# A change to a kernel

A Trainium2 kernel in Tile. Each change is traced through the code before it is run; then its result is given, and at the end why.

## The inputs

From the reference program:

~~~python
D_MODEL = 2048
BATCH = 1
SEQ = 256
DEPTH = 2
A_HEAD_DIM = 128
A_WIDTH = D_MODEL // 2
A_HEADS = A_WIDTH // A_HEAD_DIM
DILATED_BRANCHES = ((128, 1), (512, 4), (2048, 16))
BAND_BLOCK = 128
B_CHANNELS = D_MODEL - A_WIDTH
CONV_WIDTH = 31
C_HEADS = 4
C_V_WIDTH = D_MODEL
C_V_DIM = C_V_WIDTH // C_HEADS
C_QK_DIM = C_V_DIM // 2
C_QK_WIDTH = C_HEADS * C_QK_DIM
C_CHUNK = 64
FFN_HIDDEN = 4 * D_MODEL
DEEPNORM_ALPHA = (2 * DEPTH) ** 0.25
DEEPNORM_BETA = (8 * DEPTH) ** -0.25
LN_EPS = 1e-5
N_EVEN = (DEPTH + 1) // 2
N_ODD = DEPTH // 2
EVEN_IN_WIDTH = 3 * A_WIDTH + 2 * B_CHANNELS
ODD_IN_WIDTH = 2 * C_QK_WIDTH + 2 * C_V_WIDTH + 2 * C_HEADS
kernel_name = "dilated_conv_mlstm_deepnorm_hybrid"
_drawn_inputs = setup_inputs
def setup_inputs(seed: int = 0) -> dict:
    key = jax.random.key(seed)
    ks = iter(jax.random.split(key, 32))
    def nrm(shape, scale):
        return scale * jax.random.normal(next(ks), shape, jnp.float32)
    D = D_MODEL
    x = nrm((BATCH, SEQ, D), 1.0)
    even_col = jnp.ones((EVEN_IN_WIDTH,), jnp.float32).at[2 * A_WIDTH:3 * A_WIDTH].set(DEEPNORM_BETA)
    even_w_in = nrm((N_EVEN, D, EVEN_IN_WIDTH), D ** -0.5) * even_col
    even_conv_w = nrm((N_EVEN, CONV_WIDTH, B_CHANNELS), CONV_WIDTH ** -0.5)
    even_conv_b = nrm((N_EVEN, B_CHANNELS), 0.02)
    even_conv_ln_g = 1.0 + nrm((N_EVEN, B_CHANNELS), 0.05)
    even_conv_ln_b = nrm((N_EVEN, B_CHANNELS), 0.02)
    even_w_out = nrm((N_EVEN, D, D), D ** -0.5 * DEEPNORM_BETA)
    odd_col = jnp.ones((ODD_IN_WIDTH,), jnp.float32).at[2 * C_QK_WIDTH:2 * C_QK_WIDTH + C_V_WIDTH].set(DEEPNORM_BETA)
    odd_w_in = nrm((N_ODD, D, ODD_IN_WIDTH), D ** -0.5) * odd_col
    odd_igate_b = nrm((N_ODD, C_HEADS), 0.1)
    odd_fgate_b = jnp.linspace(3.0, 6.0, C_HEADS, dtype=jnp.float32)[None, :] + nrm((N_ODD, C_HEADS), 0.1)
    odd_norm_g = 1.0 + nrm((N_ODD, C_V_WIDTH), 0.05)
    odd_w_out = nrm((N_ODD, C_V_WIDTH, D), C_V_WIDTH ** -0.5 * DEEPNORM_BETA)
    mix_ln_g = 1.0 + nrm((DEPTH, D), 0.05)
    mix_ln_b = nrm((DEPTH, D), 0.02)
    ffn_w1 = nrm((DEPTH, D, FFN_HIDDEN), D ** -0.5 * DEEPNORM_BETA)
    ffn_w2 = nrm((DEPTH, FFN_HIDDEN, D), FFN_HIDDEN ** -0.5 * DEEPNORM_BETA)
    ffn_ln_g = 1.0 + nrm((DEPTH, D), 0.05)
    ffn_ln_b = nrm((DEPTH, D), 0.02)
    return {"x": x, "even_w_in": even_w_in, "even_conv_w": even_conv_w, "even_conv_b": even_conv_b,
            "even_conv_ln_g": even_conv_ln_g, "even_conv_ln_b": even_conv_ln_b, "even_w_out": even_w_out,
            "odd_w_in": odd_w_in, "odd_igate_b": odd_igate_b, "odd_fgate_b": odd_fgate_b,
            "odd_norm_g": odd_norm_g, "odd_w_out": odd_w_out, "mix_ln_g": mix_ln_g, "mix_ln_b": mix_ln_b,
            "ffn_w1": ffn_w1, "ffn_w2": ffn_w2, "ffn_ln_g": ffn_ln_g, "ffn_ln_b": ffn_ln_b}
def setup_inputs(seed=0):
    import zlib
    import numpy as np
    out = dict(_drawn_inputs(seed))
    spreads = {}
    factors = {'even_conv_b': 8.0,
     'even_conv_ln_g': 6.087,
     'even_conv_ln_b': 8.0,
     'odd_igate_b': 64.0,
     'odd_norm_g': 6.064}
    for name, (base, spread) in spreads.items():
        noise = np.random.default_rng([zlib.crc32(name.encode()), seed]).standard_normal(out[name].shape)
        drawn = base * np.exp(spread * noise) if base else spread * noise
        out[name] = __import__('jax').numpy.asarray(drawn.astype(out[name].dtype))
    for name, factor in factors.items():
        out[name] = (out[name] * factor).astype(out[name].dtype)
    return out
~~~

## The kernel

This version passes the check below.

~~~python
import math
from contextlib import ExitStack
import numpy as np
import concourse.bass as bass
import concourse.tile as tile
from concourse import mybir
from concourse._compat import with_exitstack
FT = mybir.dt.float32
FR = mybir.dt.float32r
I32 = mybir.dt.int32
AF = mybir.ActivationFunctionType
OP = mybir.AluOpType
D = 2048
T = 256
KT = D // 128
DEPTH = 2
ALPHA = float((2 * DEPTH) ** 0.25)
EPS = 1e-5
HID = 4 * D
TAPS = 31
NH = 8
EQ = float(128 ** -0.5)
NBUF = 8
XBUF = 4
RAWBUF = 4
SKEW = 6
HOLD = 4
MAGIC = float(0x5F3759DF - 0x00400000)
TAP_RATE = 1.72
GATE_AT = [64 * (k // 4) + 8 * (k % 4) for k in range(KT)]
GW = 64 * 3 + 24 + 128
class Group:
    def __init__(self, name, w, base, act, pairs):
        self.name, self.w, self.base, self.act, self.pairs = name, w, base, act, pairs
def stage_order(items, head, tail):
    n, d, order = len(items), SKEW, []
    lo = 0
    if head:
        lo = 8
        order += [(t, 0) for t in items[:d]]
        for i in range(lo - d):
            order += [(items[i], 1), (items[d + i], 0)]
        order += [(t, 1) for t in items[lo - d:lo]]
    hi = n - d if tail else n
    order += [(t, tb) for t in items[lo:hi] for tb in (0, 1)]
    return order + [(t, tb) for tb in (0, 1) for t in items[hi:]]
@with_exitstack
def trunk_kernel(ctx, tc, a, out):
    nc = tc.nc
    V, A, PE, SY = nc.vector, nc.scalar, nc.tensor, nc.sync
    const = ctx.enter_context(tc.tile_pool(name="const", bufs=1, side="left"))
    acts = ctx.enter_context(tc.tile_pool(name="acts", bufs=1, side="left"))
    wraw = ctx.enter_context(tc.tile_pool(name="wraw", bufs=RAWBUF, side="left"))
    wsplit = ctx.enter_context(tc.tile_pool(name="wsplit", bufs=NBUF, side="left"))
    stat = ctx.enter_context(tc.tile_pool(name="stat", bufs=4, side="left"))
    psum = ctx.enter_context(tc.tile_pool(name="psum", bufs=2, space=bass.MemoryType.PSUM))
    ctx.enter_context(tc.manual_schedule())
    act = {}
    for n in "AB":
        act[n] = (acts.tile([128, KT, T], FR, name=f"act{n}h"), acts.tile([128, KT, T], FR, name=f"act{n}l"))
    ident = const.tile([128, 128], FT, name="ident")
    ones = const.tile([128, 128], FT, name="ones")
    eps = const.tile([128, 2], FT, name="eps")
    groups = []
    for i, n in enumerate(("u0", "u1", "u2", "u3", "v0", "k0", "q0", "k1", "q1", "v1")):
        groups.append(Group("E" + n, "we_in", i * 8, "A", [(2 * j, 2 * j + 1) for j in range(8)]))
    for half in range(2):
        for n in range(4):
            groups.append(Group(f"EO{half}{n}", "we_out", (half * 4 + n) * 4, "B",
                                [(8 * half + 2 * j, 8 * half + 2 * j + 1) for j in range(4)]))
    full = [(2 * j, 2 * j + 1) for j in range(8)]
    def ffn(layer):
        for c in range(4):
            for n in range(4):
                groups.append(Group(f"F{layer}u{c}{n}", f"w1_{layer}", (c * 4 + n) * 8, "A", full))
            for n in range(4):
                groups.append(Group(f"F{layer}d{c}{n}", f"w2_{layer}", (c * 4 + n) * 8, "B", full))
    ffn(0)
    for i, n in enumerate(("k0", "q0", "v0", "v1", "o0", "o1", "k1", "q1", "v2", "v3", "o2", "o3")):
        groups.append(Group("D" + n, "wo_in", i * 8, "A", full))
    for n in range(4):
        groups.append(Group(f"DO{n}", "wo_out", n * 8, "B", full))
    ffn(1)
    tiles, stages = [], {}
    for g in groups:
        for i in range(len(g.pairs)):
            key = {"E": 0, "F0": 1, "D": 2, "F1": 3}[g.name[:1] if g.name[0] != "F" else g.name[:2]]
            stages.setdefault(key, []).append((g, len(tiles), i))
            tiles.append((g.w, g.base + i))
    steps = []
    for key in range(4):
        steps += stage_order(stages[key], key > 0, True)
    units = []
    last, first_use, start, end, when, seen = {}, {}, {}, {}, {}, {}
    for u, ((g, j, i), tb) in enumerate(steps):
        k = seen.get((g.name, tb), 0)
        seen[g.name, tb] = k + 1
        units.append((g, j, g.pairs[i], tb, k == 0, k == len(g.pairs) - 1))
        start.setdefault(g.name, u)
        first_use.setdefault(j, u)
        last[j] = when[g.name, i, tb] = end[g.name, tb] = u
    hold = set()
    tasks = {}
    def at(u, f, *args):
        tasks.setdefault(u, []).append((f, args))
    raws, hl = {}, {}
    state = {"raw": 0, "split": 0}
    extra = {"pool": None}
    slots = {"base": [], "extra": []}
    def load_one():
        j = state["raw"]
        if j < len(tiles):
            w, i = tiles[j]
            raws[j] = wraw.tile([128, 1024], FT, name="raw")
            if j == 0:
                for c in (slice(0, 512), slice(512, 1024)):
                    SY.dma_start(raws[j][:, c], a[w][i][:, c])
            else:
                SY.dma_start(raws[j], a[w][i])
            state["raw"] += 1
    def split_one(u):
        j = state["split"]
        if j == len(tiles) or (u in hold and first_use[j] > u + HOLD):
            return
        for k, pool, n in (("extra", extra["pool"], XBUF), ("base", wsplit, NBUF)):
            if pool is None:
                continue
            while slots[k] and last[slots[k][0]] < u:
                slots[k].pop(0)
            if len(slots[k]) < n:
                slots[k].append(j)
                break
        else:
            return
        r = raws.pop(j)
        h = pool.tile([128, 1024], FR, name="wh")
        l = pool.tile([128, 1024], FR, name="wl")
        for c in (slice(0, 512), slice(512, 1024)) if j == 0 else (slice(0, 1024),):
            A.activation(h[:, c], r[:, c], AF.Copy)
            V.tensor_tensor(l[:, c], r[:, c], h.bitcast(FT)[:, c], op=OP.subtract)
        hl[j] = (h, l)
        state["split"] += 1
        load_one()
    def open_extra():
        extra["s"] = ExitStack()
        extra["pool"] = extra["s"].enter_context(tc.tile_pool(name="wsplit2", bufs=XBUF, side="right"))
    def stop_extra():
        extra["pool"] = None
    def close_extra():
        extra["s"].close()
        slots["extra"].clear()
    def to_act(name, kt, tp, cols, src=None):
        h, l = act[name]
        A.activation(h[:, kt, cols], tp, AF.Copy)
        V.tensor_tensor(l[:, kt, cols], tp, h.bitcast(FT)[:, kt, cols], op=OP.subtract)
    def transpose4(src, width=4):
        tp = psum.tile([128, 512], FT, name="tp")
        for i in range(width):
            PE.transpose(tp[:, i * 128:(i + 1) * 128], src[:, i * 128:(i + 1) * 128], ident)
        return tp
    def rsqrt(v, n, pool, shape, tag):
        nh = pool.tile(shape, FT, name=tag + "nh")
        yi = pool.tile(shape, I32, name=tag + "yi")
        y = pool.tile(shape, FT, name=tag + "y")
        t = pool.tile(shape, FT, name=tag + "t")
        V.tensor_scalar(nh, v, EPS, -0.5, op0=OP.add, op1=OP.mult)
        V.tensor_scalar(yi, nh.bitcast(I32), 0x7FFFFFFF, 1, op0=OP.bitwise_and, op1=OP.logical_shift_right)
        V.tensor_scalar(y.bitcast(I32), yi, -1.0, MAGIC, op0=OP.mult, op1=OP.add)
        for _ in range(3):
            if n == 1:
                V.scalar_tensor_tensor(t, y, nh, y, op0=OP.mult, op1=OP.mult)
            else:
                V.tensor_tensor(t, y, y, op=OP.mult)
                V.tensor_tensor(t, t, nh, op=OP.mult)
            V.scalar_tensor_tensor(y, t, 1.5, y, op0=OP.add, op1=OP.mult)
        return y
    xh, xl = act["A"]
    def load_x(i):
        r = wraw.tile([128, 1024], FT, name="raw")
        for c in (slice(0, 512), slice(512, 1024)) if i == 0 else (slice(0, 1024),):
            SY.dma_start(r[:, c], a["xt"][i][:, c])
        return r
    def split_x(i, r):
        n = 2 if i == 0 else 4
        for k in range(0, 4, n):
            s = slice(4 * i + k, 4 * i + k + n)
            r3 = r[:, k * T:(k + n) * T].rearrange("p (k t) -> p k t", t=T)
            A.activation(xh[:, s, :], r3, AF.Copy)
            V.tensor_tensor(xl[:, s, :], r3, xh.bitcast(FT)[:, s, :], op=OP.subtract)
    r = load_x(0)
    load_one()
    split_x(0, r)
    for i in range(1, 4):
        r = load_x(i)
        split_one(0)
        load_one()
        split_x(i, r)
        split_one(0)
    while state["raw"] < state["split"] + RAWBUF:
        load_one()
    SY.dma_start(ident, a["ident"])
    V.memset(ones, 1.0 / 1024.0)
    V.memset(eps, EPS)
    def warm(f):
        A.activation(eps[:, 1:2], eps[:, 0:1], f)
    cstack = ctx.enter_context(ExitStack())
    conv_p = cstack.enter_context(tc.tile_pool(name="convp", bufs=1, side="left"))
    astack = ExitStack()
    att_p = astack.enter_context(tc.tile_pool(name="attp", bufs=1, side="right"))
    box = {}
    PAD = TAPS - 1
    hT = conv_p.tile([128, 8, PAD + T], FT, name="hT")
    cv = conv_p.tile([128, 8, T], FT, name="cv")
    cpar = conv_p.tile([128, 8, TAPS + 3], FT, name="cpar")
    def even_consts():
        SY.dma_start(cpar, a["cpar"])
        V.memset(hT[:, :, 0:PAD], 0.0)
    at(0, even_consts)
    def glu(acc, i, tb):
        sg = conv_p.tile([128, 256], FT, name="c1", bufs=4)
        gl = conv_p.tile([128, 256], FT, name="c2", bufs=4)
        A.activation(sg, acc[:, 256:], AF.Sigmoid)
        V.tensor_tensor(gl, acc[:, :256], sg, op=OP.mult)
        box["glu", i, tb] = gl
    def glu_t(i, tb):
        tp = transpose4(box.pop(("glu", i, tb)), 2)
        A.activation(hT[:, 2 * i:2 * i + 2, PAD + tb * 128:PAD + (tb + 1) * 128],
                     tp[:, :256].rearrange("p (c t) -> p c t", t=128), AF.Copy)
    def tap(ct, k):
        w = cpar[:, ct, k:k + 1]
        if k == 0:
            V.tensor_scalar(cv[:, ct, :], hT[:, ct, 0:T], w, cpar[:, ct, TAPS:TAPS + 1],
                            op0=OP.mult, op1=OP.add)
        else:
            V.scalar_tensor_tensor(cv[:, ct, :], hT[:, ct, k:k + T], w, cv[:, ct, :],
                                   op0=OP.mult, op1=OP.add)
    posts = {}
    for i in range(4):
        posts[f"Eu{i}"] = lambda acc, tb, u, i=i: (at(u + 1, glu, acc, i, tb), at(u + 7, glu_t, i, tb))
    pos = 0.0
    for i in range(4):
        pos = max(pos, end[f"Eu{i}", 1] + 9)
        for k in range(TAPS):
            for ct in (2 * i, 2 * i + 1):
                at(int(pos), tap, ct, k)
                pos += 1.0 / TAP_RATE
    conv_end = int(pos) + 1
    def conv_mean(lo, hi):
        if lo == 0:
            box["cm"] = psum.tile([128, 512], FT, name="sd")
        for ct in range(lo, hi):
            PE.matmul(box["cm"][:, :T], ones, cv[:, ct, :], start=ct == 0, stop=ct == 7)
    def conv_center(ct):
        V.tensor_tensor(cv[:, ct, :], cv[:, ct, :], box["cm"][:, :T], op=OP.subtract)
        sq = conv_p.tile([128, T], FT, name="c1", bufs=4)
        A.activation(sq, cv[:, ct, :], AF.Square)
        box["sq", ct] = sq
    def conv_var(ct):
        if ct == 0:
            box["cvar"] = psum.tile([128, 512], FT, name="sd")
        PE.matmul(box["cvar"][:, :T], ones, box.pop(("sq", ct)), start=ct == 0, stop=ct == 7)
    def conv_rstd():
        box["crs"] = rsqrt(box.pop("cvar")[:, :T], 0, conv_p, [128, T], "c")
    def conv_norm(ct):
        dn = conv_p.tile([128, T], FT, name="c2", bufs=4)
        V.tensor_tensor(dn, cv[:, ct, :], box["crs"], op=OP.mult)
        box["cz", ct] = dn
    def conv_silu(ct):
        dn = box["cz", ct]
        A.activation(dn, dn, AF.Silu, scale=cpar[:, ct, TAPS + 1:TAPS + 2], bias=cpar[:, ct, TAPS + 2:TAPS + 3])
        A.activation(act["B"][0][:, 8 + ct, :], dn, AF.Copy)
    def conv_low(ct):
        dn = box.pop(("cz", ct))
        h, l = act["B"]
        V.tensor_tensor(l[:, 8 + ct, :], dn, h.bitcast(FT)[:, 8 + ct, :], op=OP.subtract)
    u = conv_end + 1
    at(min(u, max(u - 3, start["EO00"] + 5)), conv_mean, 0, 6)
    at(u, conv_mean, 6, 8)
    at(u + 1, warm, AF.Silu)
    for ct in range(8):
        at(u + 2 + ct // 2, conv_center, ct)
        at(u + 4 + ct // 2, conv_var, ct)
    at(u + 9, conv_rstd)
    for ct in range(8):
        at(u + 12 + ct, conv_norm, ct)
        at(u + 13 + ct, conv_silu, ct)
        at(u + 14 + ct, conv_low, ct)
    conv_done = u + 26
    assert u + 18 <= start["EO10"], (conv_end, u, start["EO10"])
    qT, kT, vv = {}, {}, {}
    def evac(acc, key, tb, scale):
        s = att_p.tile([128, 512], FT, name="stg", bufs=2)
        A.activation(s, acc, AF.Copy, scale=scale)
        box["stg", key, tb] = s
    def evac_t(key, tb, store, pool, tag):
        tp = transpose4(box.pop(("stg", key, tb)))
        if tb == 0:
            store[key] = pool.tile([128, 4, T], FT, name=tag)
        A.activation(store[key][:, :, tb * 128:(tb + 1) * 128], tp.rearrange("p (c t) -> p c t", t=128), AF.Copy)
    def v_evac(acc, key, tb, pool, store, bufs):
        if tb == 0:
            store[key] = pool.tile([128, 2, 512], FT, name="vv", bufs=bufs)
        A.activation(store[key][:, tb, :], acc, AF.Copy)
    for i in range(2):
        posts[f"Eq{i}"] = lambda acc, tb, u, i=i: (at(u + 1, evac, acc, ("q", i), tb, EQ),
                                                   at(u + 4, evac_t, ("q", i), tb, qT, att_p, "qT"))
        posts[f"Ek{i}"] = lambda acc, tb, u, i=i: (at(u + 1, evac, acc, ("k", i), tb, 1.0),
                                                   at(u + 5, evac_t, ("k", i), tb, kT, att_p, "kT"))
        posts[f"Ev{i}"] = lambda acc, tb, u, i=i: at(u + 1, v_evac, acc, i, tb, att_p, vv, 2)
    def bias_load(h):
        b = att_p.tile([128, 384], FT, name="bias", bufs=3)
        SY.dma_start(b, a["abias"][h])
        box["bias", h] = b
    def scores(h):
        i, j = divmod(h, 4)
        q, k = qT["q", i], kT["k", i]
        s = psum.tile([128, 512], FT, name="sd")
        PE.matmul(s[:, 0:128], q[:, j, 0:128], k[:, j, 0:128], start=True, stop=True)
        PE.matmul(s[:, 128:384], q[:, j, 128:256], k[:, j, 0:256], start=True, stop=True)
        b = box.pop(("bias", h))
        p = att_p.tile([128, 384], FT, name="P", bufs=4)
        nm = stat.tile([128, 2], FT, name="nm")
        sm = stat.tile([128, 2], FT, name="sm")
        rs = stat.tile([128, 2], FT, name="rs")
        for tb, c in ((0, slice(0, 128)), (1, slice(128, 384))):
            V.tensor_tensor_reduce(out=p[:, c], in0=s[:, c], in1=b[:, c], scale=-1.0, scalar=3.0e38,
                                   op0=OP.add, op1=OP.min, accum_out=nm[:, tb:tb + 1])
        for tb, c in ((0, slice(0, 128)), (1, slice(128, 384))):
            A.activation(p[:, c], p[:, c], AF.Exp, scale=-1.0, bias=nm[:, tb:tb + 1], accum_out=sm[:, tb:tb + 1])
        box["P", h] = (p, sm, rs)
    def soft_scale(h):
        p, sm, rs = box["P", h]
        V.reciprocal(rs, sm)
        for tb, c in ((0, slice(0, 128)), (1, slice(128, 384))):
            A.activation(p[:, c], p[:, c], AF.Copy, scale=rs[:, tb:tb + 1])
        box["P", h] = p
    def p_t(h):
        tp = transpose4(box.pop(("P", h)), 3)
        pt = att_p.tile([128, 384], FT, name="PT", bufs=5)
        A.activation(pt[:, 0:256], tp[:, 0:256], AF.Copy)
        A.activation(pt[:, 256:384], tp[:, 256:384], AF.Copy)
        box["PT", h] = pt
    def pv(h):
        i, j = divmod(h, 4)
        pt, v = box.pop(("PT", h)), vv[i]
        o = psum.tile([128, 512], FT, name="sd")
        c = slice(j * 128, (j + 1) * 128)
        PE.matmul(o[:, 0:256], v[:, 0, c], pt[:, 0:256], start=True, stop=False)
        PE.matmul(o[:, 128:256], v[:, 1, c], pt[:, 256:384], start=False, stop=True)
        to_act("B", h, o[:, :T], slice(0, T))
    at(start["Ek0"], warm, AF.Exp)
    u = start["Ek1"] + 5
    for h in range(4):
        at(u + 2 * h - 3, bias_load, h)
        at(u + 2 * h, scores, h)
        at(u + 2 * h + 2, soft_scale, h)
        at(u + 2 * h + 7, p_t, h)
        at(u + 2 * h + 10, pv, h)
    u = start["Ev1"] + 5
    for h in range(4, 8):
        at(u + (h - 4) - 3, bias_load, h)
        at(u + 3 * (h - 4) // 2, scores, h)
        at(u + 3 * (h - 4) // 2 + 2, soft_scale, h)
        at(u + 3 * (h - 4) // 2 + 6, p_t, h)
        at(start["EO00"] + 2 + (h - 4), pv, h)
    res = {}
    rstack = ctx.enter_context(ExitStack())
    fstack = {}
    def open_res():
        astack.close()
        rp = rstack.enter_context(tc.tile_pool(name="resp", bufs=1, side="right"))
        res["x"] = rp.tile([128, 2, D], FT, name="xres")
        for n in range(4):
            for tb in range(2):
                c = slice(n * 512, (n + 1) * 512)
                at(start["EO00"] + 7 + 4 * n, SY.dma_start, res["x"][:, tb, c], a["xres"][tb][:, c])
    at(start["EO00"] + 6, open_res)
    def open_ffn(g, b, u):
        st = ExitStack()
        p = st.enter_context(tc.tile_pool(name="ffnp", bufs=1, side="left"))
        fstack["s"], fstack["p"] = st, p
        load_gb(g, b, u)
    def load_gb(g, b, u):
        p = fstack["p"]
        box["g"] = p.tile([128, D], FT, name="gB")
        box["b"] = p.tile([128, D], FT, name="bB")
        for n in range(4):
            for k, (name, t) in enumerate(((g, box["g"]), (b, box["b"]))):
                src = a[name]
                at(u + 4 * n + 2 * k, SY.dma_start, t[:, n * 512:(n + 1) * 512],
                   bass.AP(tensor=src.tensor, offset=src.offset + n * 512, ap=[[0, 128], [1, 512]]))
    def conv_close():
        cstack.close()
        open_extra()
        open_ffn("mg0", "mb0", conv_done + 1)
    at(conv_done + 1, conv_close)
    stats = {}
    def z_add(acc, n, tb, scale, fin):
        c = res["x"][:, tb, n * 512:(n + 1) * 512]
        if scale:
            V.scalar_tensor_tensor(c, c, ALPHA, acc, op0=OP.mult, op1=OP.add)
        else:
            V.tensor_tensor(c, c, acc, op=OP.add)
        if fin:
            if n == 0:
                stats[tb] = stat.tile([128, 4, 6], FT, name="bns")
            V.bn_stats(out=stats[tb][:, n, :], in_=c)
    def ln_stats(tb):
        mv = stat.tile([128, 2], FT, name="mv")
        sd = stat.tile([128, 1], FT, name="lnsd")
        nh = stat.tile([128, 1], FT, name="lnh")
        y = stat.tile([128, 1], FT, name="lny")
        t = stat.tile([128, 1], FT, name="lnt")
        V.bn_aggr(out=mv, in_=stats[tb])
        A.activation(sd, mv[:, 1:2], AF.Sqrt, bias=eps[:, 0:1])
        V.tensor_scalar(nh, mv[:, 1:2], EPS, -0.5, op0=OP.add, op1=OP.mult)
        V.reciprocal(y, sd)
        V.scalar_tensor_tensor(t, y, nh, y, op0=OP.mult, op1=OP.mult)
        V.scalar_tensor_tensor(y, t, 1.5, y, op0=OP.add, op1=OP.mult)
        box["mean", tb] = mv[:, 0:1]
        box["rstd", tb] = y
    def ln_apply(tb, n):
        s = slice(n * 512, (n + 1) * 512)
        c = res["x"][:, tb, s]
        V.scalar_tensor_tensor(c, c, box["mean", tb], box["g"][:, s], op0=OP.subtract, op1=OP.mult)
        V.scalar_tensor_tensor(c, c, box["rstd", tb], box["b"][:, s], op0=OP.mult, op1=OP.add)
    def ln_t(tb, n):
        tp = transpose4(res["x"][:, tb, n * 512:(n + 1) * 512])
        to_act("A", slice(4 * n, 4 * n + 4), tp.rearrange("p (c t) -> p c t", t=128),
               slice(tb * 128, (tb + 1) * 128))
    def ln_out(tb, n):
        SY.dma_start(out[tb * 128:(tb + 1) * 128, n * 512:(n + 1) * 512], res["x"][:, tb, n * 512:(n + 1) * 512])
    def layer_norm(tb, u, nxt, final=False):
        at(u + 1, ln_stats, tb)
        if final:
            for n in range(4):
                at(u + 2, ln_apply, tb, n)
                at(u + 2, ln_out, tb, n)
            return
        if tb == 0:
            at(u - 1, warm, AF.Sqrt)
            hold.update(range(u, when[nxt, 6, 1]))
        for n in range(4):
            need = when[nxt, 2 * n, tb]
            at(u + 1 + n, ln_apply, tb, n)
            at(max(u + 2 + n, min(u + 4 + 2 * n, need - 1)), ln_t, tb, n)
    def relu2(acc, tb):
        r = fstack["p"].tile([128, 512], FT, name="rl", bufs=3)
        A.activation(r, acc, AF.Relu)
        A.activation(r, r, AF.Square)
        box["rl", tb] = r
    def relu2_t(n, tb):
        tp = transpose4(box.pop(("rl", tb)))
        to_act("B", slice(4 * n, 4 * n + 4), tp.rearrange("p (c t) -> p c t", t=128),
               slice(tb * 128, (tb + 1) * 128))
    for half in range(2):
        for n in range(4):
            def p(acc, tb, u, half=half, n=n):
                at(u + 1, z_add, acc, n, tb, half == 0, half == 1)
                if (half, n) == (1, 3):
                    layer_norm(tb, u, "F0u00")
            posts[f"EO{half}{n}"] = p
    for layer in range(2):
        for c in range(4):
            for n in range(4):
                def p(acc, tb, u, n=n):
                    at(u + 1, relu2, acc, tb)
                    at(u + 4, relu2_t, n, tb)
                posts[f"F{layer}u{c}{n}"] = p
                def p(acc, tb, u, layer=layer, c=c, n=n):
                    at(u + 1, z_add, acc, n, tb, c == 0, c == 3)
                    if (c, n) == (3, 3):
                        layer_norm(tb, u, "Dk0", final=layer == 1)
                posts[f"F{layer}d{c}{n}"] = p
        at(start[f"F{layer}u10"], load_gb, f"fg{layer}", f"fb{layer}", start[f"F{layer}u10"])
    odd = {}
    def open_odd():
        fstack["s"].close()
        st = ExitStack()
        odd["s"] = st
        p = odd["p"] = st.enter_context(tc.tile_pool(name="oddp", bufs=1, side="left"))
        odd["gw"] = p.tile([128, GW], FT, name="gw")
        odd["gwh"] = p.tile([128, GW], FR, name="gwh")
        odd["gwl"] = p.tile([128, GW], FR, name="gwl")
        odd["gb"] = p.tile([4, 2], FT, name="gbias")
        odd["sel"] = p.tile([4, 4, 128], FT, name="sel")
        odd["mask"] = p.tile([128, 384], FT, name="mask")
        SY.dma_start(odd["gw"], a["gw"])
        for n in ("gb", "sel", "mask"):
            SY.dma_start(odd[n], a[n])
        A.activation(odd["gwh"], odd["gw"], AF.Copy)
        V.tensor_tensor(odd["gwl"], odd["gw"], odd["gwh"].bitcast(FT), op=OP.subtract)
    at(start["Dk0"], stop_extra)
    at(start["Dk0"] + 15, close_extra)
    at(start["Dk0"] + 15, open_odd)
    def gates(k0):
        if k0 == 0:
            odd["gp"] = psum.tile([128, 512], FT, name="sd")
        o = odd["gp"][:, :T]
        h, l = act["A"]
        for kt in range(k0, k0 + 4):
            w = slice(GATE_AT[kt], GATE_AT[kt] + 128)
            PE.matmul(o, odd["gwh"][:, w], h[:, kt, :], start=kt == 0, stop=False)
            PE.matmul(o, odd["gwh"][:, w], l[:, kt, :], start=False, stop=False)
            PE.matmul(o, odd["gwl"][:, w], h[:, kt, :], start=False, stop=kt == KT - 1)
    def small(n):
        return odd["p"].tile([4, T], FT, name="g_" + n)
    def gates_act():
        ig, z, e, s, zero = small("ig"), small("z"), small("e"), small("s"), small("zero")
        odd["ig"], odd["z"], odd["e"], odd["sp"], odd["zero"] = ig, z, e, s, zero
        V.memset(zero, 0.0)
        A.activation(ig, odd["gp"][0:4, :T], AF.Copy)
        A.activation(z, odd["gp"][32:36, :T], AF.Copy)
        V.tensor_scalar(ig, ig, odd["gb"][:, 0:1], None, op0=OP.add)
        V.tensor_scalar(z, z, odd["gb"][:, 1:2], None, op0=OP.add)
        V.scalar_tensor_tensor(e, z, -1.0, z, op0=OP.mult, op1=OP.max)
        A.activation(e, e, AF.Exp, scale=-1.0)
        A.activation(s, e, AF.Ln, bias=1.0)
    def gates_scan():
        ig, z, e, s, zero = (odd[n] for n in ("ig", "z", "e", "sp", "zero"))
        V.scalar_tensor_tensor(z, z, 0.0, s, op0=OP.min, op1=OP.subtract)
        b, aa, mm, nm = small("b"), small("a"), small("M"), small("nm")
        V.tensor_tensor_scan(b, z, zero, 0.0, op0=OP.add, op1=OP.add)
        V.tensor_tensor(aa, ig, b, op=OP.subtract)
        V.tensor_tensor_scan(mm, aa, zero, 0.0, op0=OP.max, op1=OP.max)
        V.tensor_tensor(nm, b, mm, op=OP.add)
        odd["a"], odd["M"], odd["m"] = aa, mm, nm
    def gates_back():
        tp = psum.tile([128, 512], FT, name="tp")
        for tb in range(2):
            PE.transpose(tp[:, tb * 4:tb * 4 + 4], odd["a"][:, tb * 128:(tb + 1) * 128], ident[0:4, 0:4])
            PE.transpose(tp[:, 8 + tb * 4:8 + tb * 4 + 4], odd["m"][:, tb * 128:(tb + 1) * 128], ident[0:4, 0:4])
        odd["aT"] = odd["p"].tile([128, 8], FT, name="aT")
        odd["em"] = odd["p"].tile([128, 8], FT, name="em")
        V.tensor_copy(odd["aT"], tp[:, 0:8])
        A.activation(odd["em"], tp[:, 8:16], AF.Exp, scale=-1.0)
    def decay(h):
        p = psum.tile([128, 512], FT, name="sd")
        PE.matmul(p[:, 0:256], odd["sel"][:, h, :], odd["M"], start=True, stop=True)
        PE.matmul(p[:, 256:384], odd["sel"][:, h, :], odd["M"][:, 128:256], start=True, stop=True)
        w = odd["p"].tile([128, 384], FT, name="wd", bufs=2)
        V.tensor_tensor(w, odd["mask"], p[:, :384], op=OP.subtract)
        A.activation(w[:, 0:256], w[:, 0:256], AF.Exp, bias=odd["aT"][:, h:h + 1])
        A.activation(w[:, 256:384], w[:, 256:384], AF.Exp, bias=odd["aT"][:, 4 + h:5 + h])
        box["wd", h] = w
    def sqk(h):
        i, j = divmod(h, 2)
        q, k = odd["qT"]["q", i], odd["kT"]["k", i]
        s = psum.tile([128, 512], FT, name="sd")
        for d in range(2):
            PE.matmul(s[:, 0:256], k[:, 2 * j + d, 0:128], q[:, 2 * j + d, :], start=d == 0, stop=d == 1)
        for d in range(2):
            PE.matmul(s[:, 256:384], k[:, 2 * j + d, 128:256], q[:, 2 * j + d, 128:256], start=d == 0, stop=d == 1)
        w = box["wd", h]
        V.tensor_tensor(w, w, s[:, :384], op=OP.mult)
    SW = ((0, slice(0, 128)), (1, slice(128, 256)), (1, slice(256, 384)))
    def den(h):
        w = box["wd", h]
        p = psum.tile([128, 512], FT, name="tp")
        PE.matmul(p[:, 0:1], w[:, 0:128], odd["one"], start=True, stop=True)
        PE.matmul(p[:, 1:2], w[:, 128:256], odd["one"], start=True, stop=False)
        PE.matmul(p[:, 1:2], w[:, 256:384], odd["one"], start=False, stop=True)
        n, r = stat.tile([128, 2], FT, name="dn"), stat.tile([128, 2], FT, name="dr")
        V.tensor_copy(n, p[:, 0:2])
        V.scalar_tensor_tensor(n, n, -1.0, n, op0=OP.mult, op1=OP.max)
        V.tensor_tensor(n, n, odd["em"].rearrange("p (t h) -> p t h", h=4)[:, :, h], op=OP.max)
        V.reciprocal(r, n)
        box["r", h] = r
    def norm_load(h):
        g = odd["p"].tile([128, 512], FT, name="ng", bufs=2)
        src = a["ng"]
        SY.dma_start(g, bass.AP(tensor=src.tensor, offset=src.offset + h * 512, ap=[[0, 128], [1, 512]]))
        box["ng", h] = g
    def num(h, tb):
        w, v = box["wd", h], odd["v"][h]
        p = psum.tile([128, 512], FT, name="sd")
        if tb == 0:
            PE.matmul(p, w[:, 0:128], v[:, 0, :], start=True, stop=True)
        else:
            PE.matmul(p, w[:, 128:256], v[:, 0, :], start=True, stop=False)
            PE.matmul(p, w[:, 256:384], v[:, 1, :], start=False, stop=True)
        bs, mv = stat.tile([128, 6], FT, name="obs"), stat.tile([128, 2], FT, name="omv")
        V.bn_stats(out=bs, in_=p)
        V.bn_aggr(out=mv, in_=bs)
        hn = odd["p"].tile([128, 512], FT, name="hn", bufs=4)
        V.scalar_tensor_tensor(hn, p, mv[:, 0:1], box["ng", h], op0=OP.subtract, op1=OP.mult)
        r = box["r", h][:, tb:tb + 1]
        rv = stat.tile([128, 1], FT, name="orv")
        V.scalar_tensor_tensor(rv, r, mv[:, 1:2], r, op0=OP.mult, op1=OP.mult)
        y = rsqrt(rv, 1, stat, [128, 1], "ln")
        s = stat.tile([128, 1], FT, name="os", bufs=6)
        V.tensor_tensor(s, y, r, op=OP.mult)
        box["hn", h, tb] = (hn, s)
    def gate_out(acc, h, tb):
        sg = odd["p"].tile([128, 512], FT, name="sg", bufs=2)
        A.activation(sg, acc, AF.Sigmoid)
        hn, s = box["hn", h, tb]
        V.scalar_tensor_tensor(hn, hn, s, sg, op0=OP.mult, op1=OP.mult)
    def gate_out_t(h, tb):
        hn, s = box.pop(("hn", h, tb))
        tp = transpose4(hn)
        to_act("B", slice(4 * h, 4 * h + 4), tp.rearrange("p (c t) -> p c t", t=128),
               slice(tb * 128, (tb + 1) * 128))
    odd["qT"], odd["kT"], odd["v"] = {}, {}, {}
    def odd_evac(acc, key, tb, scale):
        s = odd["p"].tile([128, 512], FT, name="stg", bufs=2)
        A.activation(s, acc, AF.Copy, scale=scale)
        box["stg", key, tb] = s
    for i in range(2):
        def p(acc, tb, u, i=i):
            at(u + 1, odd_evac, acc, ("q", i), tb, 1.0 / 16.0)
            at(u + 3, lambda: evac_t(("q", i), tb, odd["qT"], odd["p"], "qT"))
        posts[f"Dq{i}"] = p
        def p(acc, tb, u, i=i):
            d = max(u + 1, start["Dk0"] + 16)
            at(d, odd_evac, acc, ("k", i), tb, 1.0)
            at(d + 2, lambda: evac_t(("k", i), tb, odd["kT"], odd["p"], "kT"))
        posts[f"Dk{i}"] = p
    for h in range(4):
        def p(acc, tb, u, h=h):
            at(u + 1, lambda: v_evac(acc, h, tb, odd["p"], odd["v"], 2))
        posts[f"Dv{h}"] = p
        def p(acc, tb, u, h=h):
            at(u + 1, gate_out, acc, h, tb)
            at(u + 3, gate_out_t, h, tb)
        posts[f"Do{h}"] = p
    def odd_one():
        odd["one"] = odd["p"].tile([128, 1], FT, name="one")
        V.memset(odd["one"], 1.0)
    u = start["Dq0"]
    at(u, odd_one)
    for k in range(4):
        at(u + 3 + k, gates, 4 * k)
    at(u + 7, gates_act)
    at(u + 10, gates_scan)
    at(u + 15, gates_back)
    for i in range(2):
        u = start[f"Dv{2 * i}"]
        for j in range(2):
            h = 2 * i + j
            at(u + 2 + 2 * j, decay, h)
            at(u + 6 + 2 * j, sqk, h)
            at(u + 9 + 2 * j, den, h)
            at(u + 8 + 2 * j, norm_load, h)
            for tb in range(2):
                at(end[f"Dv{h}", 1] + 3 + 2 * tb, num, h, tb)
    def close_odd():
        odd["s"].close()
        open_extra()
        open_ffn("mg1", "mb1", start["DO0"] + 6)
    at(start["DO0"] + 6, close_odd)
    for n in range(4):
        def p(acc, tb, u, n=n):
            at(u + 1, z_add, acc, n, tb, True, True)
            if n == 3:
                layer_norm(tb, u, "F1u00")
        posts[f"DO{n}"] = p
    accs = {}
    n_units = len(units)
    def run_tasks(u):
        i = 0
        while i < len(tasks.get(u, [])):
            f, args = tasks[u][i]
            f(*args)
            i += 1
    for u, (g, j, kts, tb, fst, lst) in enumerate(units):
        run_tasks(u)
        split_one(u)
        if fst:
            accs[g.name, tb] = psum.tile([128, 512], FT, name="acc", bufs=4)
        acc = accs[g.name, tb]
        h, l = act[g.act]
        wh, wl = hl[j]
        c = slice(tb * 128, (tb + 1) * 128)
        for kk, kt in enumerate(kts):
            w = slice(kk * 512, (kk + 1) * 512)
            s0, s1 = fst and kk == 0, lst and kk == 1
            PE.matmul(acc, h[:, kt, c], wh[:, w], start=s0, stop=False)
            PE.matmul(acc, h[:, kt, c], wl[:, w], start=False, stop=False)
            PE.matmul(acc, l[:, kt, c], wh[:, w], start=False, stop=s1)
        if lst:
            posts[g.name](acc, tb, u)
    for u in range(n_units, n_units + 16):
        run_tasks(u)
    fstack["s"].close()
    close_extra()
def _tiles(w, kpairs=None):
    k, n = w.shape
    t = w.reshape(k // 256, 2, 128, n // 512, 512).transpose(3, 0, 2, 1, 4)
    return np.ascontiguousarray(t).reshape(-1, 128, 1024)
def _bias_table():
    t = np.arange(T)[:, None]
    s = np.arange(T)[None, :]
    d = t - s
    mult = np.zeros((T, T))
    for window, dil in ((128, 1), (512, 4), (2048, 16)):
        mult += (d >= 0) & (d % dil == 0) & (d <= window)
    tab = np.empty((NH, 128, 384), np.float32)
    for h in range(NH):
        slope = 2.0 ** (-8.0 * (h + 1) / NH)
        b = np.where(mult > 0, -slope * d + np.log(np.maximum(mult, 1)), -1e30)
        tab[h, :, :128] = b[:128, :128]
        tab[h, :, 128:] = b[128:, :]
    return tab
def _mask():
    s = np.arange(128)[:, None]
    t = np.arange(256)[None, :]
    m = np.where(s <= t, 0.0, -1e30)
    return np.concatenate([m, m[:, :128]], 1).astype(np.float32)
def kernel(**inputs):
    import concourse.bacc as _bacc
    from concourse.bass_utils import run_bass_kernel_spmd as _run
    i = {k: np.asarray(v) for k, v in inputs.items()}
    x = i["x"].reshape(T, D)
    arr = {}
    arr["ident"] = np.eye(128, dtype=np.float32)
    arr["xt"] = x.T.reshape(4, 4, 128, T).transpose(0, 2, 1, 3).reshape(4, 128, 1024)
    arr["xres"] = x.reshape(2, 128, D)
    w = i["even_w_in"][0]
    q, k, v, ua, ug = (w[:, c * 1024:(c + 1) * 1024] for c in range(5))
    cols = []
    for n in range(4):
        cols += [ua[:, n * 256:(n + 1) * 256], ug[:, n * 256:(n + 1) * 256]]
    cols += [v[:, :512], k[:, :512], q[:, :512], k[:, 512:], q[:, 512:], v[:, 512:]]
    arr["we_in"] = _tiles(np.concatenate(cols, 1))
    w = i["even_w_out"][0]
    arr["we_out"] = np.concatenate([_tiles(w[:1024]), _tiles(w[1024:])], 0)
    par = np.concatenate([i["even_conv_w"][0], i["even_conv_b"], i["even_conv_ln_g"], i["even_conv_ln_b"]], 0)
    arr["cpar"] = par.reshape(TAPS + 3, 8, 128).transpose(2, 1, 0)
    arr["abias"] = _bias_table()
    w = i["odd_w_in"][0]
    q, k, v, o, gt = w[:, :1024], w[:, 1024:2048], w[:, 2048:4096], w[:, 4096:6144], w[:, 6144:]
    cols = [k[:, :512], q[:, :512], v[:, :1024], o[:, :1024], k[:, 512:], q[:, 512:], v[:, 1024:], o[:, 1024:]]
    arr["wo_in"] = _tiles(np.concatenate(cols, 1))
    gw = np.zeros((128, GW), np.float32)
    for n, c in enumerate(GATE_AT):
        gw[:, c:c + 4] = gt[n * 128:(n + 1) * 128, :4]
        gw[:, c + 32:c + 36] = gt[n * 128:(n + 1) * 128, 4:]
    arr["gw"] = gw
    arr["gb"] = np.stack([i["odd_igate_b"][0], i["odd_fgate_b"][0]], 1)
    sel = np.zeros((4, 4, 128), np.float32)
    for h in range(4):
        sel[h, h] = 1.0
    arr["sel"] = sel
    arr["mask"] = _mask()
    arr["ng"] = i["odd_norm_g"][0]
    arr["wo_out"] = _tiles(i["odd_w_out"][0])
    for n in range(DEPTH):
        arr[f"w1_{n}"] = _tiles(i["ffn_w1"][n])
        w2 = i["ffn_w2"][n]
        arr[f"w2_{n}"] = np.concatenate([_tiles(w2[c * 2048:(c + 1) * 2048]) for c in range(4)], 0)
        arr[f"mg{n}"], arr[f"mb{n}"] = i["mix_ln_g"][n], i["mix_ln_b"][n]
        arr[f"fg{n}"], arr[f"fb{n}"] = i["ffn_ln_g"][n], i["ffn_ln_b"][n]
    nc = _bacc.Bacc("TRN2", target_bir_lowering=False, num_devices=1, dynamic_dma_scratch_size=1024)
    arrays, aps = {}, {}
    for n, v in arr.items():
        arrays["in_" + n] = np.ascontiguousarray(v)
        aps[n] = nc.dram_tensor("in_" + n, v.shape, mybir.dt.from_np(v.dtype), kind="ExternalInput").ap()
    out = nc.dram_tensor("out_0", (T, D), FT, kind="ExternalOutput").ap()
    with tile.TileContext(nc) as tc:
        trunk_kernel(tc, aps, out)
    r = _run(nc, [arrays], core_ids=[0])
    return r.results[0]["out_0"].reshape(1, T, D)
~~~

## The check

Each version is built for the chip and then run in the instruction-level simulator with its race detector on. The run must end, and the outputs must be finite and agree with the reference within bounds. A version can fail by a data race, a semaphore race, a deadlock, NaN or inf, wrong values, a read of memory that it has not written, or a refusal by the build. The simulator fills memory that was never written with NaN and refuses most reads of bytes that still belong to an earlier tile. Tile gives a tile its slot at its first write; tiles of one tag take their slots in the order in which the code first writes them, while other ready work may be reordered; a deadlock over slots is found when the kernel is built.

## Change 1, to the kernel above

~~~diff
--- before.py
+++ after.py
@@ -215,7 +215,8 @@
     def even_consts():
         SY.dma_start(cpar, a["cpar"])
         V.memset(hT[:, :, 0:PAD], 0.0)
-    at(0, even_consts)
+    at(1, even_consts)
+    at(4, warm, AF.Sigmoid)
     def glu(acc, i, tb):
         sg = conv_p.tile([128, 256], FT, name="c1", bufs=4)
         gl = conv_p.tile([128, 256], FT, name="c2", bufs=4)
@@ -256,9 +257,14 @@
         A.activation(sq, cv[:, ct, :], AF.Square)
         box["sq", ct] = sq
     def conv_var(ct):
+        sq = box.pop(("sq", ct))
         if ct == 0:
+            box["sum"] = sq
+            return
+        V.tensor_tensor(box["sum"], box["sum"], sq, op=OP.add)
+        if ct == 7:
             box["cvar"] = psum.tile([128, 512], FT, name="sd")
-        PE.matmul(box["cvar"][:, :T], ones, box.pop(("sq", ct)), start=ct == 0, stop=ct == 7)
+            PE.matmul(box["cvar"][:, :T], ones, box.pop("sum"), start=True, stop=True)
     def conv_rstd():
         box["crs"] = rsqrt(box.pop("cvar")[:, :T], 0, conv_p, [128, T], "c")
     def conv_norm(ct):
@@ -351,11 +357,11 @@
     at(start["Ek0"], warm, AF.Exp)
     u = start["Ek1"] + 5
     for h in range(4):
-        at(u + 2 * h - 3, bias_load, h)
-        at(u + 2 * h, scores, h)
-        at(u + 2 * h + 2, soft_scale, h)
-        at(u + 2 * h + 7, p_t, h)
-        at(u + 2 * h + 10, pv, h)
+        at(u + 3 * h - 3, bias_load, h)
+        at(u + 3 * h, scores, h)
+        at(u + 3 * h + 2, soft_scale, h)
+        at(u + 3 * h + 6, p_t, h)
+        at(u + 3 * h + 10, pv, h)
     u = start["Ev1"] + 5
     for h in range(4, 8):
         at(u + (h - 4) - 3, bias_load, h)
~~~

### Trace

1. The diff, hunk by hunk.
   - Hunk 1: `even_consts` moves from unit 0 to unit 1, and a `warm(AF.Sigmoid)` is added at unit 4. It touches `cpar`, `hT[:, :, 0:PAD]` and `eps[:, 1:2]`.
   - Hunk 2: `conv_var` no longer issues eight matmuls. It keeps the tile of ct 0 as `box["sum"]`, adds the others into it on VectorE, and issues one matmul at ct 7. It touches tag `c1` (`bufs=4`), tag `sd` (2 PSUM slots) and `ones`.
   - Hunk 3: heads 0 to 3 of the attention are spaced by 3 units instead of 2, and `p_t` comes at +6 instead of +7. It touches tags `bias` (3), `P` (4), `PT` (5), `sd`, `tp`, `qT`, `kT` and `stat` (4).

2. Hunk 1, first reads. Do `cpar` and the pad of `hT` have a writer before their first reader? The first `tap` is placed at `end["Eu0", 1] + 9`. Eu0 has 8 pairs with two units each, so its end is unit 15 and the first tap is at unit 24. The DMA and the memset at unit 1 come earlier in code, and Tile adds the waits. The warm call reads `eps[:, 0:1]`, which `V.memset(eps, EPS)` wrote during setup, and writes only column 1. This closes.

3. Hunk 3, heads 0 to 3. Each group is 16 units; with s = `start["Ek1"]`, scores fall at s+5, s+8, s+11 and s+14. Does a new `kT` overwrite the one head 3 reads? `kT` has one slot. Ek1 tb 0 ends at s+14, and its `evac_t` is at +5, so s+19, after the s+14 scores. The new `qT` comes later still, from Eq1. `pv` of head 3 is at s+24, and its `vv[0]` has its own slot of two.

4. Hunk 3, rotating tags. A bias is loaded 3 units before its scores, so one or two are live against 3. `P` lives from u+3h to u+3h+6, about three live against 4. `PT` lives four units, at most two against 5. `soft_scale` at +2 still precedes `p_t` at +6. No shortage appears here.

5. Hunk 2, the arithmetic. `ones` holds 1/1024, and summing the eight squares before the matmul gives the same mean. The matmul has `start=True, stop=True`, which per the Trainium skill's PSUM page (a `first_mm` matmul overwrites) needs no prior state. ct 7 runs at u+4+3 = u+7, and `conv_rstd` at u+9 pops `cvar`. The `cm` tile was last read at u+5, so `sd` pressure falls. The operands of the add are SBUF tiles starting at partition 0, which VectorE accepts. Values are sound.

6. Hunk 2, slots of `c1`. The tiles come from `sq = conv_p.tile([128, T], FT, name="c1", bufs=4)` in `conv_center`. The task lists, in order of appending, are:
   - u+2: center 0, 1. u+3: center 2, 3.
   - u+4: var 0, var 1, center 4, center 5.
   - u+5: var 2, var 3, center 6, center 7.
   - u+6: var 4, 5. u+7: var 6, 7.

   Before the change, var 0 and var 1 were the last reads of tiles 0 and 1, so centers 4 and 5 found two released slots. After it, tile 0 stays live as the sum until the matmul of var 7.

7. Is there a slot for tile 5? At center 4, tiles 0 to 3 own all four slots and only tile 1 is finished, by the add of var 1. Should slots rotate strictly, tile 4 needs tile 0's slot: its release needs var 7, which needs tile 4. That is a cycle at once. Should slots come from a free pool, tile 4 takes tile 1's slot. Tile 5 then has none until var 2's add, which the code writes one unit later.

8. Does waiting for a later release suffice to hang? Startup offers a comparison. At i=3, `raw` holds x3, w5, w6 and w7 when `load_one` asks for w8, whose slot also frees only later in code. There the waiter is a DMA on the sync queue, and the release comes from ScalarE and VectorE work that does not follow it on that queue. So a late release alone is not fatal; the question is what stands between Square 5 and var 2's add.

9. The engine queues around it. Square 5 is `A.activation(sq, cv[:, ct, :], AF.Square)` on ScalarE. The Trainium skill (TensorE page) says ScalarE and VectorE queues are strict FIFO. After it in code, `split_one(u+4)` issues `A.activation(h...)` and `V.tensor_tensor(l...)`, the latter reading `h`. The add of var 2 comes after that on VectorE. Kept in code order, the chain is: Square 5 waits on add 2; add 2 stands behind the `l` subtraction; that waits on the `h` copy, which stands behind Square 5. It closes on itself.

10. Does a split fall there? In this region each weight tile takes two units (tb 0, tb 1), so a base slot frees every second unit and one split occurs at u+4 or u+5. If it is at u+5, the same cycle appears for tile 7: tile 6 takes tile 3's slot, and tile 7 needs add 4 at u+6, behind the split at u+5. Either phase has a cycle. The assert `u + 18 <= start["EO10"]` keeps both units away from the stage tail, where the order changes.

11. What could escape: a free pool together with a builder that moves the `h` copy and later adds ahead of the blocked Square. The kernel enters `tc.manual_schedule()`, which suggests code order per engine; its exact freedom is not printed. The older code kept releases ahead of first writes in this loop, and the four slots of `c1` were exactly enough.

12. Weighing. Hunks 1 and 3 close, and the values of hunk 2 are sound. The accumulator holding a `c1` slot leaves three slots for a pipeline that needs four. Strict rotation hangs, and so does code order with a free pool; only reordering around the blocked write escapes. The forecast is a slot deadlock, found at the build.

Verdict before the run: it deadlocks (chance of passing: 23 in 100).

### Result

The version deadlocked.

~~~text
DeadlockException: Deadlock detected!
Tile raw_2414 (needed by I-2415, InstDMACopy from kernel.py::119) is waiting for a slot of tag 'raw' (without tag= or offset=, a tile's tag is its name) of pool 'wraw' (bufs=4); all of that tag's slots are held by raw_2303, raw_2334, raw_2356, raw_2383.
Tile c1_2408 (needed by I-2409, InstActivation from kernel.py::257) is waiting for a slot of tag 'c1' (without tag= or offset=, a tile's tag is its name) of pool 'convp' (bufs=4); all of that tag's slots are held by c1_2374, c1_2392, c1_2395, c1_2405.
If the tiles on a line above must be live at the same time, raise bufs= for their tag or give some of them another tag.
  line 766, in kernel: with tile.TileContext(nc) as tc:
~~~

## Trying a fix

Steps 6, 7 and 9 found it. `c1_2408` is the fifth-index square; `c1_2374`, likely the kept sum, `c1_2392`, `c1_2395` and `c1_2405` fill `bufs=4`. `raw_2414` merely queues behind the blocked split. A repair must supply one slot for the sum.

~~~diff
--- before.py
+++ after.py
@@ -219,5 +219,5 @@
     at(4, warm, AF.Sigmoid)
     def glu(acc, i, tb):
-        sg = conv_p.tile([128, 256], FT, name="c1", bufs=4)
+        sg = conv_p.tile([128, 256], FT, name="c1", bufs=5)
         gl = conv_p.tile([128, 256], FT, name="c2", bufs=4)
         A.activation(sg, acc[:, 256:], AF.Sigmoid)
@@ -254,5 +254,5 @@
     def conv_center(ct):
         V.tensor_tensor(cv[:, ct, :], cv[:, ct, :], box["cm"][:, :T], op=OP.subtract)
-        sq = conv_p.tile([128, T], FT, name="c1", bufs=4)
+        sq = conv_p.tile([128, T], FT, name="c1", bufs=5)
         A.activation(sq, cv[:, ct, :], AF.Square)
         box["sq", ct] = sq
~~~

With five slots, square 4 takes the fifth and square 5 takes that of square 1, whose add precedes it in code. Squares 6 and 7 take those of squares 2 and 3, released by the adds of the unit before. Both requests of the tag state the same count. The cost is 1 KiB per partition beside `attp`: about 217 KiB in all, below the roughly 219 KiB of the `oddp` phase, which already builds. A hidden fault in the head spacing is the small remaining risk. Chance of passing: 93 in 100.

The patched version passed the check.

The run confirms that one more `c1` slot cures the slot deadlock; the patched version was not run on a chip. It adds no ordering and gives up only 1 KiB per partition. The head spacing passed too, but was not tested alone. The forecast's "released by the adds of the unit before" is false: the adds of ct 2 and 3 are in u+5, queued ahead of centers 6 and 7. The cause's "must supply one slot" is too strong: earlier adds could also release slots in time.

## Why change 1 failed

The deciding rule, in the message, is that a tile's first write waits while all slots of its tag are held; here the releasing add came later in code, behind work that in turn waited for that write. The middle links rest on code order and in-order queues. Before the change, each `conv_var` matmul was its tile's last reader, so ct 0 and 1 were released before ct 4 and 5.

On a chip. The build stops while the instructions are being ordered, so no program exists and nothing reaches a chip.

The trace in hindsight. The trace's forecast was right. Step 9 decided it, with steps 6 and 7 supplying the slot count. The message settles step 7's alternative: slots come from a free pool, since ct 4 did get a slot and ct 5 is the waiter. The ids also place the split in the same unit as ct 5's Square, the first branch of step 10; its other branch is not run. Step 4 is false at "about three live against 4": `p_t` of head h is queued before `scores` of head h+2 in the same unit, so two are live, which leaves its conclusion standing. Step 11 rested on the unprinted freedom of `tc.manual_schedule()`; the result shows that no reordering escaped. The patched version passed with the sum still held in `c1`, so the fault was the slot count and not the accumulation.

To carry over. When a change turns a rotating tile into an accumulator, recount that tag's slots at each first write with the accumulator held throughout. If one is short, follow the engine queues from the blocked write to the instruction that would release a slot.
